# A change to a kernel

A Trainium2 kernel in Tile. Each change is traced through the code before it is run; then its result is given, and at the end why.

## The inputs

From the reference program:

~~~python
D_MODEL = 1024
BATCH = 1
SEQ = 256
DEPTH = 2
GRID_W = 64
CTX_LEN = 256
Q_BLOCK = 128
ROPE_THETA = 10000.0
EPS = 1e-6
NA_HEADS = 4
NA_DH = 64
NA_KH = 8
NA_KW = 16
HY_W = 256
HY_SHORT = 3
HY_BANDS = 16
HY_EMB = 1 + 2 * HY_BANDS
HY_FFN = 64
HY_FAST_DECAY = 0.3
HY_SLOW_DECAY = 1.5
HY_TARGET = 1e-2
GQA_HEADS = 4
GQA_KV = 2
GQA_DH = 64
DIFF_HEADS = 4
DIFF_DH = 32
DIFF_DV = 64
N_BRANCH = 4
BRANCH_W = 256
PEER_HEADS = 8
PEER_NKEYS = 128
PEER_DK = 128
PEER_TOPK = 16
PEER_EXPERTS = PEER_NKEYS * PEER_NKEYS
PEER_CHUNK = 128
NA_W = NA_HEADS * NA_DH
GQA_QW = GQA_HEADS * GQA_DH
GQA_KVW = GQA_KV * GQA_DH
DIFF_QW = DIFF_HEADS * 2 * DIFF_DH
DIFF_VW = DIFF_HEADS * DIFF_DV
_SPLITS = (NA_W, NA_W, NA_W, 3 * HY_W, GQA_QW, GQA_KVW, GQA_KVW, DIFF_QW, DIFF_QW, DIFF_VW, N_BRANCH * D_MODEL)
SPLIT_IDX = tuple(int(s) for s in np.cumsum(_SPLITS)[:-1])
IN_W = int(sum(_SPLITS))
kernel_name = 'hybrid_diffusion_na_hyena_gqa_diff_peer'
~~~

The reference program's inputs, by name, type and shape:

~~~text
x: float32 [1, 256, 1024]
c: float32 [1, 1024]
ctx: float32 [1, 256, 1024]
c_ctx: float32 [1024]
w_mod: float32 [2, 1024, 6144]
b_mod: float32 [2, 6144]
norm1_g: float32 [2, 1024]
norm2_g: float32 [2, 1024]
w_in: float32 [2, 1024, 6912]
na_rpb: float32 [2, 4, 15, 31]
hy_short_w: float32 [2, 3, 768]
hy_short_b: float32 [2, 768]
hy_w1: float32 [2, 33, 64]
hy_b1: float32 [2, 64]
hy_w2: float32 [2, 64, 64]
hy_b2: float32 [2, 64]
hy_w3: float32 [2, 64, 64]
hy_b3: float32 [2, 64]
hy_w4: float32 [2, 64, 512]
hy_freq: float32 [2, 3, 64]
hy_bias: float32 [2, 256]
gqa_qn: float32 [2, 64]
gqa_kn: float32 [2, 64]
diff_lq1: float32 [2, 32]
diff_lk1: float32 [2, 32]
diff_lq2: float32 [2, 32]
diff_lk2: float32 [2, 32]
diff_subln: float32 [2, 64]
w_branch: float32 [2, 4, 256, 1024]
w_out: float32 [2, 1024, 1024]
peer_wq: float32 [2, 1024, 1024]
peer_keys: float32 [2, 8, 2, 128, 64]
peer_u: float32 [2, 16384, 1024]
peer_v: float32 [2, 16384, 1024]
final_g: float32 [1024]
~~~

## The kernel

This version passes the check below. Parts that the changes do not touch are left out, as marked.

~~~python
import math
from contextlib import ExitStack
import numpy as np
import concourse.bass as bass
import concourse.tile as tile
from concourse import mybir
F32 = mybir.dt.float32
F32R = mybir.dt.float32r
U32 = mybir.dt.uint32
I32 = mybir.dt.int32
AF = mybir.ActivationFunctionType
ALU = mybir.AluOpType
AX = mybir.AxisListType
PSUM = bass.MemoryType.PSUM
DRAM = bass.MemoryType.DRAM
P = 128
D = 1024
KD = 8
T = 512
EPS = 1e-6
DEPTH = 2
NU_MOD = 24
NEG = -1e30
TWO_PI = 2.0 * math.pi
C1 = 6.28125
C2 = float(np.float32(TWO_PI - 6.28125))
# ... lines 27 to 32 stand in the diff
CO_C64, CO_S64 = CO_MASK + 256, CO_MASK + 256 + 128
CO_C32, CO_S32 = CO_S64 + 128, CO_S64 + 128 + 64
N_CST = CO_S32 + 64
FO_WIN, FO_ZT, FO_DFT = 0, 1024, 1280
N_FC = FO_DFT + 512
SM_BMOD, SM_G1, SM_G2, SM_FG, SM_SHORT, SM_SUBLN = 0, 48, 56, 64, 72, 96
N_SM = 97
FS_FB, FS_W1, FS_W4 = 0, 6, 6 + 192
# ... lines 41 to 56 stand in the diff
        for i in range(32):
# ... lines 58 to 70 stand in the diff
    c = np.zeros((P, N_CST), f32)
    k = np.zeros((P, N_KEEP), f32)
    x = np.zeros((P, N_FC), f32)
    k[:, CO_ID:CO_ID + 128] = np.eye(P, dtype=f32)
# ... lines 75 to 84 left out
    fwd = np.concatenate([cos, s_nyq], axis=1)
# ... lines 86 to 92 left out
    inv = np.concatenate([ire, iim], axis=0)
# ... lines 94 to 98 left out
    wb = (ww * bands).astype(f32)
# ... lines 100 to 106 left out
    lo = np.clip(col - 8, 0, 48)
# ... lines 108 to 110 left out
    rows, cols = (np.arange(256) // 64).astype(f32), (np.arange(256) % 64).astype(f32)
    for half, oc, os in ((16, CO_C64, CO_S64), (8, CO_C32, CO_S32)):
# ... lines 113 to 119 left out
        c[:, oc:oc + 2 * w4] = np.concatenate(parts_c, 1).reshape(2, P, w4).transpose(1, 0, 2).reshape(P, 2 * w4)
        c[:, os:os + 2 * w4] = np.concatenate(parts_s, 1).reshape(2, P, w4).transpose(1, 0, 2).reshape(P, 2 * w4)
    return k, c, x
def lay_out(i):
    g = {k: np.asarray(v) for k, v in i.items()}
    a = {}
    h = np.concatenate([g['ctx'][0], g['x'][0]], axis=0)
    a['hT'] = h.T.reshape(KD, P, T).transpose(1, 0, 2)
    cc = np.stack([g['c_ctx'], g['c'][0]], axis=1)
    a['cT'] = cc.reshape(KD, P, 2).transpose(1, 0, 2)
    a['cR'] = cc.T
    a['kc'], a['cst'], a['fc'] = constants()
    def cols(w):
        m = w.shape[1] // 128
        return list(w.reshape(KD, P, m, 128).transpose(2, 1, 0, 3).reshape(m, P, 1024))
# ... lines 135 to 150 stand in the diff
            'gate': gates, 'out': cols(g['w_out'][l]), 'wq': cols(g['peer_wq'][l]),
        }
        for k, w in parts.items():
            for m, u in enumerate(w):
                U[l, k, m] = u
        sm = np.zeros((P, N_SM), np.float32)
        sm[:, SM_BMOD:SM_BMOD + 48] = g['b_mod'][l].reshape(48, P).T
        sm[:, SM_G1:SM_G1 + 8] = g['norm1_g'][l].reshape(8, P).T
        sm[:, SM_G2:SM_G2 + 8] = g['norm2_g'][l].reshape(8, P).T
        sm[:, SM_FG:SM_FG + 8] = g['final_g'].reshape(8, P).T
        sw = np.concatenate([g['hy_short_w'][l], g['hy_short_b'][l][None]], axis=0)
        sm[:, SM_SHORT:SM_SHORT + 24] = sw.reshape(4, 6, P).transpose(2, 1, 0).reshape(P, 24)
        sm[:, SM_SUBLN] = np.tile(g['diff_subln'][l], 2)
        SM.append(sm)
        fs = np.zeros((64, N_FS), np.float32)
        fs[:, FS_FB:FS_FB + 3] = g['hy_freq'][l].T
        fs[:, FS_FB + 3:FS_FB + 6] = np.stack([g['hy_b1'][l], g['hy_b2'][l], g['hy_b3'][l]], axis=1)
# ... lines 168 to 170 left out
        fs[:, FS_W4:FS_W4 + 512] = g['hy_w4'][l]
        FS.append(fs)
        RB.append(np.concatenate([g['gqa_qn'][l]] * 4 + [g['gqa_kn'][l]] * 2 + [g['diff_lq1'][l], g['diff_lk1'][l],
# ... lines 174 to 182 stand in the diff
    a['HB'] = np.stack(HB)
    a['keys'] = g['peer_keys'].transpose(0, 2, 4, 1, 3).reshape(DEPTH, P, 1024)
    pad = np.zeros((DEPTH, 4, 15, 127), np.float32)
    pad[..., 48:79] = g['na_rpb'][..., ::-1]
    a['rpb'] = pad
    a['U'] = g['peer_u'].reshape(DEPTH, P, P, KD, P).transpose(0, 2, 4, 3, 1).reshape(DEPTH, P, P, D)
    a['UR'] = g['peer_u'][0]
    a['V'] = g['peer_v'].reshape(DEPTH, P, P, D).transpose(0, 2, 1, 3)
    return {k: np.ascontiguousarray(v) for k, v in a.items()}
def run_all(gen):
    for _ in gen:
        pass
class Filler:
    def __init__(self):
        self.q = []
    def add(self, *gens):
        self.q += gens
    def step(self):
        while self.q:
            try:
                next(self.q[0])
                return True
            except StopIteration:
                self.q.pop(0)
        return False
    def flush(self):
        while self.step():
            pass
    def weave(self, main, per_step):
        due = 0.0
        for _ in main:
            due += per_step
# ... lines 215 to 222 stand in the diff
    keep = ctx.enter_context(tc.tile_pool(name="keep", bufs=1))
    wp = ctx.enter_context(tc.tile_pool(name="wp", bufs=2))
    sml = ctx.enter_context(tc.tile_pool(name="sml", bufs=2))
    psp = ctx.enter_context(tc.tile_pool(name="psp", bufs=1, space=PSUM))
    dr = ctx.enter_context(tc.tile_pool(name="dr", bufs=1, space=DRAM))
    def tap(name, t, c0=0):
        if dbg is not None and name in dbg:
            sp.dma_start(dbg[name][..., c0:], t[..., c0:])
    def mm_tile():
        return psp.tile([P, 512], F32, name="mm", bufs=3)
    def at_tile():
        return psp.tile([P, 512], F32, name="at", bufs=3)
    tick = [0]
    def po_tile():
        tick[0] ^= 1
        return psp.tile([P, 512], F32, name=f"po{tick[0]}")
    order = unit_order()
# ... lines 240 to 258 stand in the diff
            return r
        def split(self, upto):
            while self.split_to < min(upto, len(order)):
# ... lines 262 to 276 stand in the diff
            self.split(self.n + (1 if end else 2))
            if not end:
                self.load(self.n + 3)
            r = self.hl.pop(self.n)
            self.n += 1
            return r
    c0x = ctx.enter_context(ExitStack())
    c0 = c0x.enter_context(tc.tile_pool(name="c0", bufs=1))
    stx = ctx.enter_context(ExitStack())
    start = stx.enter_context(tc.tile_pool(name="start", bufs=1))
    un = Units()
# ... lines 288 to 297 stand in the diff
    s_acc = hT
    ones = keep.tile([P, P], F32, name="ones")
    dve.memset(ones, 1.0)
    epst = keep.tile([P, 1], F32, name="epst")
    dve.memset(epst, EPS)
    act.activation(cT, cT, AF.Silu)
    mods = [keep.tile([P, 48, 2], F32, name=f"mod{l}") for l in range(DEPTH)]
    coefs = [keep.tile([P, 4, KD, 2], F32, name=f"coef{l}") for l in range(DEPTH)]
    SMs = [keep.tile([P, N_SM], F32, name=f"small{l}") for l in range(DEPTH)]
    nh = keep.tile([P, KD, T], F32R, name="nh")
    nl = keep.tile([P, KD, T], F32R, name="nl")
    def transpose(o, i):
        pe.transpose(o, i, ident)
    def mm3(ps, w, x, first, last):
        pe.matmul(ps, w[0], x[0], start=first, stop=False)
        pe.matmul(ps, w[0], x[1], start=False, stop=False)
        pe.matmul(ps, w[1], x[0], start=False, stop=last)
    def rstd_of(dst, raw, inv, m):
        act.activation(dst, raw, AF.Abs_reciprocal_sqrt, bias=epst, scale=inv)
        dve.tensor_scalar(m, raw, inv, EPS, op0=ALU.mult, op1=ALU.add)
# ... lines 318 to 331 stand in the diff
        def sum(self, k):
            pe.matmul(self.ps[:, :self.n], ones, self.sq.pop(k)[:, :self.n], start=(k == 0), stop=(k == KD - 1))
        def result(self):
            n = self.n
            r = self.sqp.tile([P, T], F32, name="n_r", bufs=1)
            rstd_of(r[:, :n], self.ps[:, :n], 1.0 / D, self.sqp.tile([P, T], F32, name="n_t", bufs=1)[:, :n])
            return r
    def norm_apply(r, coef, ia, ib, t0, sqp, tok=None):
        for k in range(KD):
            x = sqp.tile([P, T], F32, name="n_x", bufs=3)
            dve.tensor_tensor(x[:, t0:], hT[:, k, t0:], r[:, :T - t0], op=ALU.mult)
            for s in range(2):
                if 256 * s >= t0:
                    sl = slice(256 * s, 256 * s + 256)
                    act.activation(x[:, sl], x[:, sl], AF.Identity, bias=coef[:, ib, k, s:s + 1],
                                   scale=coef[:, ia, k, s:s + 1])
            if tok is not None:
                if k % 4 == 0:
                    pt = at_tile()
                transpose(pt[:, (k % 4) * 128:(k % 4) * 128 + 128], x[:, :128])
                if k % 4 == 3:
                    act.activation(tok[:, (k - 3) * 128:(k + 1) * 128], pt, AF.Copy)
            act.activation(nh[:, k, t0:], x[:, t0:], AF.Copy)
            dve.tensor_tensor(nl[:, k, t0:], x[:, t0:], nh[:, k, t0:].bitcast(F32), op=ALU.subtract)
    def sine(dst, x, k):
        dve.tensor_scalar(k, x, 1.0 / TWO_PI, MAGIC, op0=ALU.mult, op1=ALU.add)
        dve.tensor_scalar(k, k, MAGIC, None, op0=ALU.subtract)
# ... lines 359 to 361 left out
        act.activation(dst, x, AF.Sin)
    def coef_of(l, u):
        mod, S = mods[l], SMs[l]
        for (o, g, sc, sh) in ((0, SM_G1, 1, 0), (2, SM_G2, 4, 3)):
            if u == 8 * sc + 8:
# ... lines 367 to 398 stand in the diff
    for l in range(DEPTH):
# ... lines 400 to 414 stand in the diff
        q0 = 256 if last else 0
        n = T - q0
        lam_init = 0.8 - 0.6 * math.exp(-0.3 * l)
        S, mod, coef = SMs[l], mods[l], coefs[l]
        with ExitStack() as ex:
            ew = ex.enter_context(tc.tile_pool(name=f"nw{l}", bufs=1))
            if l:
# ... lines 422 to 432 stand in the diff
            un.split(un.n + 1)
            norm_apply(r, coef, 0, 1, 0, ew)
            tap(f"n{l}h", nh.bitcast(F32))
            tap(f"n{l}l", nl.bitcast(F32))
        if l == 0:
            stx.close()
# ... lines 439 to 444 stand in the diff
            cst = mix.tile([P, N_CST], F32, name="cst")
            pool.dma_start(cst, I['cst'])
            spec = mix.tile([P, 5, 256], F32, name="spec")
            def spectra():
                FS, WIN, ZT, hb, fd = k4()[:64, :N_FS], k4(), k1()[:64], k1()[:1], k2()
                pool.dma_start(FS, I['FS'][l])
                pool.dma_start(ZT, I['fc'][:64, FO_ZT:FO_ZT + 256])
                pool.dma_start(WIN, I['fc'][:, FO_WIN:FO_WIN + 1024])
                pool.dma_start(hb, I['HB'][l])
                pool.dma_start(fd, I['fc'][:, FO_DFT:FO_DFT + 512])
                yield
                hs, hx, sk = k1()[:64], k1()[:64], k1()[:64]
# ... lines 457 to 506 left out
            def qk():
                return mix.tile([P, 2, T], F32, name="qk", bufs=4)
            def vt():
                return mix.tile([P, 4, 256], F32, name="v", bufs=3)
            def k4():
                return wk.tile([P, 1024], F32, name="k4", bufs=4)
            def k2():
                return wk.tile([P, 512], F32, name="k2", bufs=6)
            def k1():
                return wk.tile([P, 256], F32, name="k1", bufs=K1)
            LATE, K1 = (2, 8) if l else (2, 5)
            def y_pair():
                return wk.tile([P, 2, T], F32R, name="yh"), wk.tile([P, 2, T], F32R, name="yl")
# ... lines 520 to 523 left out
            def proj_n(ws, tt, ps):
                sl = slice(tt * 128, tt * 128 + 128)
# ... lines 526 to 532 left out
            def proj_na(t):
                for key, t0 in (("q", q0), ("k", 0)):
                    dst = t[key] = qk()
# ... lines 536 to 569 left out
            def proj_gqa(t):
                t["q"], t["k"], t["v"] = qk(), qk(), vt()
                late = []
                for part, nhd in ((0, 4), (1, 2)):
                    dst = t["q"] if part == 0 else t["k"]
                    w = pair('gqa')
                    goff = 0 if part == 0 else 256
                    for tt in range(q0 // 128 if part == 0 else 0, 4):
                        ps = mm_tile()
                        proj_n(w, tt, ps[:, :256])
                        x, sq = k1(), k1()
                        wd = nhd * 64
                        act.activation(x, ps[:, :256], AF.Copy)
                        if part == 1:
                            act.activation(t["v"][:, tt, :128], x[:, 128:], AF.Copy)
                        dve.tensor_tensor(sq[:, :wd], x[:, :wd], x[:, :wd], op=ALU.mult)
# ... lines 586 to 592 stand in the diff
                        if tt >= 2:
                            rope(sq[:, :wd].rearrange("p (h d) -> p h d", d=64), x3, CO_C64, CO_S64, tt - 2, nhd, 16)
                            x = sq
                        if len(late) == LATE:
                            turned(*late.pop(0))
                        late.append((dst, x, tt, nhd // 2))
                        if tt % 2:
                            yield
                for z in late:
                    turned(*z)
                yield
            def proj_diff(t):
# ... lines 605 to 607 left out
                late = []
# ... lines 609 to 652 left out
            def hyena(t, y):
# ... lines 654 to 678 left out
                yh, yl = y["y"] = y_pair()
                for s in range(s0, 2):
                    for c in range(2):
# ... lines 682 to 686 left out
                        sl = slice(s * 256, s * 256 + 256)
# ... lines 688 to 690 left out
            def soft_a(ps, nk, scale, bias=None):
                E = k2()
                st = wk.tile([P, 4], F32, name="at_s", bufs=8)
# ... lines 694 to 717 left out
            def attn(kind, t, y):
                tq, tk, tv = t["q"], t["k"], t["v"]
                yh, yl = y["y"] = y_pair()
                units = [(seg, c, hf, tt) for seg in range(q0 // 256, 2) for c in range(2) for hf in range(2) for tt in range(2)]
                st = {}
# ... lines 723 to 763 left out
                def s3(u):
# ... lines 765 to 774 left out
                    if hf == 1:
                        sl = slice(seg * 256, seg * 256 + 256)
# ... lines 777 to 779 left out
            def diff(t, y):
                dq, dk, dv = t["q"], t["k"], t["v"]
                yh, yl = y["y"] = y_pair()
                units = [(tt, h) for tt in range(q0 // 128, 4) for h in range(4)]
                st = {}
# ... lines 785 to 807 left out
                def s3(u):
                    tt, h = u
                    nk = 256 * (tt // 2 + 1)
                    if h == 0:
                        st["po", tt] = po_tile()
                    po, PT = st["po", tt], st.pop(("PT", u))
# ... lines 814 to 819 left out
                    sq = k1().rearrange("p (h d) -> p h d", d=64)
                    ms = wk.tile([P, 4], F32, name="g_ms")
                    r = wk.tile([P, 4], F32, name="g_r")
# ... lines 823 to 829 stand in the diff
                    tt, h = u
                    if h < 3:
                        return
                    o = st.pop(("o", tt))
                    ps = at_tile()
# ... lines 835 to 838 left out
                    split_to(yh[:, :, tt * 128:(tt + 1) * 128], yl[:, :, tt * 128:(tt + 1) * 128], o2)
                yield from pipeline((s1, s2, s3, s4), units)
            def merge(y, first):
                yh, yl = y["y"]
                for c in range(KD):
                    w = un.next('gate')
                    pg = mm_tile()
                    proj_t(w, pg, q0)
                    sg = k2()
# ... lines 848 to 864 stand in the diff
            def ytap(b, y):
                tap(f"y{l}_{b}h", y["y"][0].bitcast(F32), q0)
                tap(f"y{l}_{b}l", y["y"][1].bitcast(F32), q0)
            fill.add(proj_na(tn))
            fill.weave(spectra(), 0.7)
            fill.flush()
            lam()
            tap(f"naq{l}", tn["q"], q0)
            fill.add(proj_gqa(tg))
            fill.weave(attn("na", tn, ys[0]), 0.35)
            fill.flush()
            tap(f"gq{l}", tg["q"], q0)
            ytap(0, ys[0])
            fill.add(proj_diff(td), merge(ys[0], True))
# ... lines 879 to 897 left out
            up = px.enter_context(tc.tile_pool(name=f"up{l}", bufs=1))
            mtok = None if last else up.tile([P, D], F32, name="mtok")
            with ExitStack() as ex:
                ew = ex.enter_context(tc.tile_pool(name=f"ew2{l}", bufs=2))
                rm = Rms(q0, ew)
                for c in range(KD):
                    w = un.next('out')
                    ps = mm_tile()
                    proj_t(w, ps, q0)
                    if c > 0:
                        rm.sum(c - 1)
                    for s in range(q0 // 256, 2):
                        sl = slice(s * 256, s * 256 + 256)
                        dve.scalar_tensor_tensor(hT[:, c, sl], ps[:, sl], mod[:, 16 + c, s:s + 1], hT[:, c, sl],
                                                 op0=ALU.mult, op1=ALU.add)
# ... lines 913 to 919 stand in the diff
        d0 = q0 + NG * 128
        nd = T - d0
        ND = nd // 128
        NB = nd // 32
        ne, own = NE[l], NE_OWN[l]
        gd = dr.tile([4, NB, P, 32, 32], F32, name=f"gd{l}")
# ... lines 926 to 932 stand in the diff
            return eng.tensor_tensor(lo, r, h.bitcast(F32), op=ALU.subtract)
# ... lines 934 to 941 stand in the diff
            if j >= P:
                return
            w = us.pop(j)
            ps = po_tile()
            for k in range(KD):
                sl = slice(k * 128, k * 128 + 128)
                mm3(ps[:, :nd], (w[0][:, sl], w[1][:, sl]), (nh[:, k, d0:], nl[:, k, d0:]), k == 0, k == KD - 1)
            z = free.pop(0)
# ... lines 950 to 963 left out
        def early(upto):
            while nu[0] < upto:
                u_next()
                yield
        gabuf = up.tile([P, own, nd], F32, name="ga")
        free = list(range(ne))
# ... lines 970 to 980 stand in the diff
                    if e < P:
                        q.append(rows())
                        pool.indirect_dma_start(out=q[-1], out_offset=None, in_=tab,
                                                in_offset=bass.IndirectOffsetOnAxis(ap=gix[:, p, e:e + 1], axis=0))
                    if e < 2:
                        continue
                    e -= 2
                    g = q.pop(0)
                    if p == 0:
                        dve.scalar_tensor_tensor(g, g, 1.0, mtok, op0=ALU.mult, op1=ALU.mult, accum_out=dot[:, e:e + 1])
                    elif e == 0:
                        dve.tensor_scalar(acc, g, dot[:, e:e + 1], None, op0=ALU.mult)
                    else:
                        dve.scalar_tensor_tensor(acc, g, dot[:, e:e + 1], acc, op0=ALU.mult, op1=ALU.add)
                    yield
# ... lines 996 to 1001 stand in the diff
                    transpose(ps[:, k * 128:(k + 1) * 128], acc[:, (4 * h + k) * 128:(4 * h + k + 1) * 128])
                for k in range(4):
                    c = 4 * h + k
                    dve.scalar_tensor_tensor(hT[:, c, :128], ps[:, k * 128:(k + 1) * 128], mod[:, 40 + c, 0:1],
                                             hT[:, c, :128], op0=ALU.mult, op1=ALU.add)
                yield
# ... lines 1008 to 1013 stand in the diff
            iT = tk.tile([P, nd], F32, name="iT")
            jT = tk.tile([P, nd], F32, name="jT")
            gT = tk.tile([P, nd], F32, name="gT")
            KEYS = tk.tile([P, 1024], F32, name="keys")
            pool.dma_start(KEYS, I['keys'][l])
            rep = tk.tile([P, 256], F32, name="rep")
            bits = tk.tile([P, 16], U32, name="bits")
            dve.memset(bits, 15)
            def top16(v, ix, x):
                nn = x.shape[-1]
# ... lines 1024 to 1053 left out
            gp = tx.enter_context(tc.tile_pool(name=f"gp{l}", bufs=2))
# ... lines 1055 to 1057 left out
            def select(i):
# ... lines 1059 to 1075 left out
                sl = gp.tile([P, 2, 8, 16], U32, name="sl", bufs=1)
# ... lines 1077 to 1157 left out
            def both(a, b, na):
                live = True
                for _ in b:
                    for _ in range(na):
                        if live:
                            live = next(a, 0) is None
                    yield
                run_all(a)
# ... lines 1166 to 1168 left out
            def routing():
                first = range(NG, NG + 2)
                for u in range(0, 8, 2):
# ... lines 1172 to 1180 stand in the diff
                for i in range(NG + 1, NT):
                    more = lists((i + 1,), range(8)) if i + 1 < NT else iter(())
                    yield from both(scatter(i - 1, (0,2)), chain(select(i), more), 2)
                end = scatter(NT - 1, (0, 2, 4))
# ... lines 1185 to 1191 stand in the diff
                    yield from select(0)
            for _ in routing():
                fill.step()
            fill.flush()
        with ExitStack() as dx:
            dp = dx.enter_context(tc.tile_pool(name=f"dp{l}", bufs=3))
            accs = [[mm_tile(), at_tile()] for i in range(ND)]
            vs, Ws, G4, vr = {}, {}, {}, {}
            if last:
                fin = dx.enter_context(tc.tile_pool(name="fin", bufs=1))
            def load_v(j):
                if j < P:
                    vr[j] = dp.tile([P, D], F32, name="vr", bufs=2) if j else v0[0]
                    sp.dma_start(vr[j], I['V'][l, j])
# ... lines 1206 to 1210 left out
            def split_v(j):
                if j >= P:
                    return
                if j:
                    h, lo = dp.tile([P, D], F32R, name="vh"), dp.tile([P, D], F32R, name="vl")
                else:
                    h, lo = [x.bitcast(F32R) for x in v0[1:]]
                vs[j] = (h, lo)
                return halves(h, lo, vr.pop(j))
            def gate(j):
                if j >= P:
                    return
                z, ga = gas.pop(j)
                if z < own:
                    free.insert(0, z)
                elif j < 50:
                    free.append(z)
                g = G4[j // 4][:, :, j % 4, :]
                gv = ga.rearrange("p (b t) -> p b t", t=32)
                dve.tensor_tensor(gv, gv, g, op=ALU.mult)
                h = dp.tile([P, nd], F32R, name="Wh", bufs=4)
# ... lines 1232 to 1244 stand in the diff
            load_g(0)
            load_v(1)
            gate(0)
            for j in range(P):
                load_v(j + 2)
                load_g(j + 4)
# ... lines 1251 to 1265 stand in the diff
                    rws = fin.tile([P, 2, D], F32, name="rws")
                    wide = fin.tile([P, 2, P], F32, name="wide", bufs=1)
                    for q in range(2):
                        for hf in range(2):
                            for k in range(4):
                                c = 4 * hf + k
                                col = mod[:, 40 + c, 1:2] if q == 0 else S[:, SM_FG + c:SM_FG + c + 1]
                                dve.tensor_copy(wide[:, k % 2], col.to_broadcast([P, P]))
                                pe.matmul(scr[0][:, k * 128:(k + 1) * 128], wide[:, k % 2], ident, start=True, stop=True)
                                transpose(scr[1][:, k * 128:(k + 1) * 128], hT[:, c, 256 + q * 128:384 + q * 128])
# ... lines 1276 to 1282 stand in the diff
                for i in range(ND):
                    for h in range(2):
                        act.activation(at[i][:, h * 512:(h + 1) * 512], accs[i][h], AF.Copy)
                for c in range(KD):
                    ps = po_tile()
                    for i in range(ND):
                        transpose(ps[:, i * 128:(i + 1) * 128], at[i][:, c * 128:(c + 1) * 128])
                    for s, a, b in ((0, d0, 256), (1, 256, T)):
                        dve.scalar_tensor_tensor(hT[:, c, a:b], ps[:, a - d0:b - d0], mod[:, 40 + c, s:s + 1], hT[:, c, a:b],
                                                 op0=ALU.mult, op1=ALU.add)
            else:
                st = fin.tile([P, 2, 4], F32, name="fst")
                for i in range(2):
                    o = fin.tile([P, D], F32, name="o_out", bufs=2)
                    for h in range(2):
# ... lines 1298 to 1311 stand in the diff
    laid = lay_out(inputs)
    nc = _bacc.Bacc("TRN2", target_bir_lowering=False, num_devices=1)
    arrays, aps = {}, {}
    for name in _INS:
        arrays[f"in_{name}_dram"] = laid[name]
        aps[name] = nc.dram_tensor(f"in_{name}_dram", laid[name].shape, F32, kind="ExternalInput").ap()
    out = nc.dram_tensor("out_0_dram", (1, 256, D), F32, kind="ExternalOutput").ap()
# ... lines 1319 to 1323 left out
~~~

## The check

Each version is built for the chip and then run in the instruction-level simulator with its race detector on. The run must end, and the outputs must be finite and agree with the reference within bounds. A version can fail by a data race, a semaphore race, a deadlock, NaN or inf, wrong values, a read of memory that it has not written, or a refusal by the build. The simulator fills memory that was never written with NaN and refuses most reads of bytes that still belong to an earlier tile. Tile gives a tile its slot at its first write; tiles of one tag take their slots in the order in which the code first writes them, while other ready work may be reordered; a deadlock over slots is found when the kernel is built.

## Change 1, to the kernel above

~~~diff
--- before.py
+++ after.py
@@ -27,6 +27,7 @@
 C3 = float(np.float32(TWO_PI - 6.28125 - float(np.float32(TWO_PI - 6.28125))))
 MAGIC = 12582912.0
 PI_LO = 3.1415925
+RSQRT_BITS = 1597463007.0
 CO_ID, CO_IOTA, N_KEEP = 0, 128, 256
 CO_DFT, CO_IDFT = 0, 1024
 CO_MASK = CO_IDFT + 1024
@@ -41,16 +42,12 @@
 N_FS = FS_W4 + 512
 RB_QK, RB_LAM = 0, 384
 N_RB = 512
-N_MOD, N_MOD1 = 48, 16
-MOD1 = ((0, 8), (8, 32), (32, 40), (40, 48))
+N_MOD, N_MOD1, N_MOD2 = 48, 16, 40
 BRANCHES = (0, 2, 3, 1)
-UW = 1280
+LATE_MOD = [(1, 'modr', u) for u in range(N_MOD)] + [(0, 'modr', u) for u in range(N_MOD2, N_MOD)]
 def unit_order():
-    mod1 = lambda p: [(1, 'mod', u) for u in range(*MOD1[p])]
-    o = [(0, 'mod', u) for u in range(N_MOD1)]
+    o = []
     for l in range(DEPTH):
-        if l:
-            o += mod1(2)
         o += [(l, 'na', i) for i in range(6)]
         o += [(l, 'gqa', i) for i in range(4)]
         o += [(l, 'dif', i) for i in range(6)]
@@ -58,13 +55,12 @@
             if i == 8:
                 o += [(l, 'hyn', i) for i in range(6)]
             o += [(l, 'gate', i)]
-            if l == 0:
+            if l == 0 and N_MOD1 + i < N_MOD2:
                 o += [(0, 'modr', N_MOD1 + i)]
         o += [(l, 'out', i) for i in range(8)]
-        o += mod1(3 if l else 0)
         o += [(l, 'wq', i) for i in range(8)]
         if l == 0:
-            o += mod1(1)
+            o += LATE_MOD
     return o
 def constants():
     f32 = np.float32
@@ -135,16 +131,17 @@
     def rows(w):
         m = w.shape[1] // 256
         return list(w.reshape(2, 4, P, m, 256).transpose(3, 0, 2, 1, 4).reshape(2 * m, P, 1024))
-    U, SM, FS, RB, HB = {}, [], [], [], []
+    U, SM, FS, RB, HB, WB = {}, [], [], [], [], []
     for l in range(DEPTH):
         wi = g['w_in'][l]
         gq = [wi[:, 1536 + 64 * hh:1600 + 64 * hh] for hh in (0, 2, 1, 3)]
-        gates = []
+        gates, wbr = [], []
         for b in BRANCHES:
-            wb = g['w_branch'][l, b].reshape(2, P, 8, 128).transpose(2, 1, 0, 3).reshape(8, P, 256)
-            gates += [np.concatenate(z, axis=1) for z in zip(cols(wi[:, 2816 + D * b:2816 + D * (b + 1)]), wb)]
+            wbr.append(g['w_branch'][l, b].reshape(2, P, 8, 128).transpose(2, 1, 0, 3).reshape(8, P, 256))
+            gates += cols(wi[:, 2816 + D * b:2816 + D * (b + 1)])
+        WB.append(np.concatenate(wbr))
         parts = {
-            'mod': cols(g['w_mod'][l]), 'modr': list(g['w_mod'][l].T.reshape(48, P, D)), 'na': cols(wi[:, 0:512]) + rows(wi[:, 512:768]),
+            'modr': list(g['w_mod'][l].T.reshape(48, P, D)), 'na': cols(wi[:, 0:512]) + rows(wi[:, 512:768]),
             'gqa': rows(np.concatenate(gq + [wi[:, 1792:2048]], axis=1)),
             'dif': rows(np.concatenate([wi[:, 2560:2816], wi[:, 2048:2560]], axis=1)),
             'hyn': cols(np.concatenate([wi[:, 1024:1536], wi[:, 768:1024]], axis=1)),
@@ -174,9 +171,10 @@
                                  g['diff_lq2'][l], g['diff_lk2'][l]]))
         HB.append(g['hy_bias'][l][None])
     order = unit_order()
-    a['W'] = np.zeros((len(order), P, UW), np.float32)
-    for m, k in enumerate(order):
-        a['W'][m, :, :U[k].shape[1]] = U[k]
+    a['W'] = np.stack([U[k] for k in order])
+    a['WB'] = np.stack(WB)
+    m0 = cols(g['w_mod'][0])
+    a['W0'] = np.stack([m0[u] for k in range(0, KD, 2) for u in (k, k + 1, KD + k, KD + k + 1)])
     a['SM'] = np.stack(SM)
     a['FS'] = np.stack(FS)
     a['RB'] = np.stack(RB)
@@ -215,8 +213,9 @@
             while due >= 1.0:
                 self.step()
                 due -= 1.0
-NE_OWN = (5, 20)
-NE = (15, 36)
+NE_OWN = (10, 20)
+NE = (20, 36)
+TAIL = 3
 def body(ctx, tc, I, out, dbg=None):
     nc = tc.nc
     pe, act, dve, pool, sp = nc.tensor, nc.scalar, nc.vector, nc.gpsimd, nc.sync
@@ -240,19 +239,18 @@
     class Units:
         def __init__(self):
             self.n = self.loaded = self.split_to = 0
-            self.raw, self.hl = {}, {}
+            self.raw, self.hl, self.wb = {}, {}, {}
         def load(self, upto):
             while self.loaded < min(upto, len(order)):
                 m = self.loaded
-                w = UW if order[m][1] == 'gate' else 1024
-                if order[m][:2] == (0, 'mod'):
-                    self.raw[m] = start.tile([P, D], F32, name="mw", bufs=8)
-                else:
-                    self.raw[m] = wp.tile([P, UW], F32, name="wraw", bufs=3)[:, :w]
-                sp.dma_start(self.raw[m], I['W'][m][:, :w])
+                self.raw[m] = wp.tile([P, D], F32, name="wraw", bufs=3)
+                sp.dma_start(self.raw[m], I['W'][m])
+                if order[m][1] == 'gate':
+                    self.wb[m] = self.wbp.tile([P, 256], F32, name="wbraw", bufs=3)
+                    sp.dma_start(self.wb[m], I['WB'][order[m][0], order[m][2]])
                 self.loaded += 1
         def plain(self, kind):
-            assert order[self.n][1] == kind and kind[:3] == 'mod'
+            assert order[self.n][1] == kind == 'modr'
             self.load(self.n + 3)
             r = self.raw.pop(self.n)
             self.n += 1
@@ -262,15 +260,20 @@
                 m = self.split_to
                 self.load(m + 1)
                 self.split_to += 1
-                if order[m][1][:3] == 'mod':
+                if order[m][1] == 'modr':
                     continue
                 r = self.raw.pop(m)
-                w = r.shape[-1]
-                h = wp.tile([P, UW], F32R, name="wh", bufs=3)[:, :w]
-                lo = wp.tile([P, UW], F32R, name="wl", bufs=3)[:, :w]
+                h = wp.tile([P, D], F32R, name="wh", bufs=3)
+                lo = wp.tile([P, D], F32R, name="wl", bufs=3)
                 act.activation(h, r, AF.Copy)
                 (pool if order[m][1] == 'wq' else dve).tensor_tensor(lo, r, h.bitcast(F32), op=ALU.subtract)
                 self.hl[m] = (h, lo)
+                if order[m][1] == 'gate':
+                    r = self.wb.pop(m)
+                    h, lo = [self.wbp.tile([P, 256], F32R, name=f"wb{x}", bufs=3) for x in range(2)]
+                    act.activation(h, r, AF.Copy)
+                    dve.tensor_tensor(lo, r, h.bitcast(F32), op=ALU.subtract)
+                    self.hl[m] += (h, lo)
         def next(self, kind):
             assert order[self.n][1] == kind, (order[self.n], kind)
             end = kind == 'wq' and order[self.n][2] == 7
@@ -288,10 +291,14 @@
     fill = Filler()
     cT = keep.tile([P, KD, 2], F32, name="cT")
     sp.dma_start(cT, I['cT'])
-    un.load(1)
+    w0 = {}
+    def load_w0(g):
+        for m in range(4 * g, 4 * g + 4):
+            w0[m] = start.tile([P, D], F32, name="mw", bufs=8)
+            sp.dma_start(w0[m], I['W0'][m])
+    load_w0(0)
     kc = keep.tile([P, N_KEEP], F32, name="kc")
     pool.dma_start(kc, I['kc'])
-    un.load(2)
     ident = kc[:, CO_ID:CO_ID + 128]
     iota = kc[:, CO_IOTA:CO_IOTA + 128]
     hT = keep.tile([P, KD, T], F32, name="hT")
@@ -318,14 +325,25 @@
         dve.tensor_tensor(m, m, dst, op=ALU.mult)
         dve.scalar_tensor_tensor(m, m, -0.5, dst, op0=ALU.mult, op1=ALU.mult)
         dve.scalar_tensor_tensor(dst, m, 1.5, dst, op0=ALU.add, op1=ALU.mult)
+    def rstd_small(dst, raw, inv, m, t):
+        dve.tensor_scalar(m, raw, inv, EPS, op0=ALU.mult, op1=ALU.add)
+        dve.tensor_scalar(t.bitcast(U32), m.bitcast(U32), 1, None, op0=ALU.logical_shift_right)
+        dve.tensor_scalar(dst.bitcast(U32), t.bitcast(U32), -1.0, RSQRT_BITS, op0=ALU.mult, op1=ALU.add)
+        for _ in range(3):
+            dve.tensor_tensor(t, dst, dst, op=ALU.mult)
+            dve.scalar_tensor_tensor(t, t, -0.5, m, op0=ALU.mult, op1=ALU.mult)
+            dve.scalar_tensor_tensor(dst, t, 1.5, dst, op0=ALU.add, op1=ALU.mult)
     def split_to(h, lo, src):
         dve.tensor_copy(h, src)
         dve.tensor_tensor(lo, src, h.bitcast(F32), op=ALU.subtract)
+    def table_for_rstd():
+        act.activation(sml.tile([P, 1], F32, name="early"), epst, AF.Abs_reciprocal_sqrt)
     class Rms:
         def __init__(self, t0, sqp):
             self.t0, self.n, self.sqp, self.k = t0, T - t0, sqp, 0
             self.ps = po_tile()
             self.sq = {}
+            table_for_rstd()
         def square(self, k):
             self.sq[k] = self.sqp.tile([P, T], F32, name="n_sq", bufs=3)
             act.activation(self.sq[k][:, :self.n], hT[:, k, self.t0:], AF.Square)
@@ -367,32 +385,10 @@
                 dve.scalar_tensor_tensor(coefs[l][:, o], mod[:, sc * 8:sc * 8 + 8], 1.0,
                                          S[:, g:g + 8][:, :, None].to_broadcast([P, 8, 2]), op0=ALU.add, op1=ALU.mult)
                 dve.tensor_copy(coefs[l][:, o + 1], mod[:, sh * 8:sh * 8 + 8])
-    def adaln(l, u0, u1):
+    def adaln_row(l, u, w, crow, junk):
         mod, S = mods[l], SMs[l]
-        for u4 in range(u0, u1, 4):
-            ps = mm_tile()
-            m = min(4, u1 - u4)
-            for u in range(u4, u4 + m):
-                w = un.plain('mod')
-                for k in range(KD):
-                    pe.matmul(ps[:2, (u - u4) * 128:(u - u4) * 128 + 128], cT[:, k, :], w[:, k * 128:(k + 1) * 128],
-                              start=(k == 0), stop=(k == KD - 1))
-                if u % 2:
-                    yield
-            row = sml.tile([2, 512], F32, name="row", bufs=2)
-            act.activation(row[:, :m * 128], ps[:2, :m * 128], AF.Copy)
-            pt = mm_tile()
-            for j in range(m):
-                pe.transpose(pt[:, 2 * j:2 * j + 2], row[:, j * 128:(j + 1) * 128], ident[:2, :2])
-            dve.tensor_tensor(mod[:, u4:u4 + m], pt[:, :2 * m].rearrange("p (j s) -> p j s", s=2),
-                              S[:, SM_BMOD + u4:SM_BMOD + u4 + m][:, :, None].to_broadcast([P, m, 2]), op=ALU.add)
-            coef_of(l, u4 + m)
-        yield
-    def adaln_row(l, u, crow, junk):
-        mod, S = mods[l], SMs[l]
-        w = un.plain('modr')
         for s in range(2):
-            dve.scalar_tensor_tensor(w if s else junk, w, 1.0, crow[:, s], op0=ALU.mult, op1=ALU.mult,
+            dve.scalar_tensor_tensor(w if s else junk, w, 1.0, crow[s], op0=ALU.mult, op1=ALU.mult,
                                      accum_out=mod[:, u, s:s + 1])
         dve.tensor_scalar(mod[:, u], mod[:, u], S[:, SM_BMOD + u:SM_BMOD + u + 1], None, op0=ALU.add)
         coef_of(l, u + 1)
@@ -400,15 +396,41 @@
         pool.dma_start(SMs[l], I['SM'][l])
     for k in range(KD):
         sp.dma_start(hT[:, k], I['hT'][:, k])
-        if k % 2:
-            un.load(un.loaded + 1)
-    un.load(N_MOD1 + 2)
+    for g in range(1, 4):
+        load_w0(g)
+        un.load(g)
     crow = c0.tile([P, 2, D], F32, name="crow")
     junk = c0.tile([P, D], F32, name="junk")
     sp.dma_start(crow, bass.AP(tensor=I['cR'].tensor, offset=I['cR'].offset, ap=[[0, P], [D, 2], [1, D]]))
     for s in range(2):
         act.activation(crow[:, s], crow[:, s], AF.Silu)
-    fill.add(adaln(0, 0, N_MOD1))
+    crow_d = dr.tile([P, 2, D], F32, name="crow_d")
+    sp.dma_start(crow_d, crow)
+    def adaln_first():
+        halves = lambda x: x.rearrange("p (a k) s -> p a k s", a=2)
+        S, coef = SMs[0], coefs[0]
+        for g in range(4):
+            ps = mm_tile()
+            for m in range(4):
+                w = w0.pop(4 * g + m)
+                for k in range(KD):
+                    pe.matmul(ps[:2, m * 128:m * 128 + 128], cT[:, k, :], w[:, k * 128:(k + 1) * 128],
+                              start=(k == 0), stop=(k == KD - 1))
+            row = sml.tile([2, 512], F32, name="row", bufs=2)
+            act.activation(row, ps[:2], AF.Copy)
+            pt = at_tile()
+            for m in range(4):
+                pe.transpose(pt[:, 2 * m:2 * m + 2], row[:, m * 128:(m + 1) * 128], ident[:2, :2])
+            v = slice(2 * g, 2 * g + 2)
+            m2 = halves(mods[0][:, :N_MOD1])[:, :, v]
+            dve.tensor_tensor(m2, pt[:, :8].rearrange("p (a k s) -> p a k s", a=2, k=2),
+                              S[:, SM_BMOD:SM_BMOD + 16].rearrange("p (a k) -> p a k", a=2)[:, :, v][..., None].to_broadcast([P, 2, 2, 2]),
+                              op=ALU.add)
+            dve.scalar_tensor_tensor(coef[:, 0, v], m2[:, 1], 1.0, S[:, SM_G1 + 2 * g:SM_G1 + 2 * g + 2][:, :, None].to_broadcast([P, 2, 2]),
+                                     op0=ALU.add, op1=ALU.mult)
+            dve.tensor_copy(coef[:, 1, v], m2[:, 0])
+            yield
+    fill.add(adaln_first())
     h_src = I['hT']
     for l in range(DEPTH):
         last = l == DEPTH - 1
@@ -422,11 +444,9 @@
                 h_src = dr.tile([P, KD, T], F32, name="hspill")
                 sp.dma_start(h_src, hT)
             rm = Rms(0, ew)
-            if l:
-                fill.add(adaln(1, *MOD1[2]))
+            fill.step()
             for k in range(KD):
                 rm.square(k)
-                fill.step()
                 rm.sum(k)
             r = rm.result()
             fill.flush()
@@ -439,6 +459,7 @@
         with ExitStack() as mx:
             mix = mx.enter_context(tc.tile_pool(name=f"mix{l}", bufs=1))
             wk = mx.enter_context(tc.tile_pool(name=f"wk{l}", bufs=2))
+            un.wbp = mix
             R = mix.tile([P, N_RB], F32, name="rows")
             rb = I['RB'][l]
             pool.dma_start(R, bass.AP(tensor=rb.tensor, offset=rb.offset, ap=[[0, P], [1, N_RB]]))
@@ -586,7 +607,7 @@
                         ms = wk.tile([P, 4], F32, name="g_ms")
                         r = wk.tile([P, 4], F32, name="g_r")
                         dve.tensor_reduce(ms[:, :nhd], sq[:, :wd].rearrange("p (h d) -> p h d", d=64), axis=AX.X, op=ALU.add)
-                        rstd_of(r[:, :nhd], ms[:, :nhd], 1.0 / 64, wk.tile([P, 4], F32, name="g_t")[:, :nhd])
+                        rstd_small(r[:, :nhd], ms[:, :nhd], 1.0 / 64, *[wk.tile([P, 4], F32, name=f"g_t{z}")[:, :nhd] for z in range(2)])
                         x3 = x[:, :wd].rearrange("p (h d) -> p h d", d=64)
                         dve.tensor_tensor(x3, x3, r[:, :nhd][:, :, None].to_broadcast([P, nhd, 64]), op=ALU.mult)
                         dve.tensor_tensor(x[:, :wd], x[:, :wd], R[:, goff:goff + wd], op=ALU.mult)
@@ -823,7 +844,7 @@
                     act.activation(o, po[:, :256].rearrange("p (h d) -> p h d", d=64), AF.Copy)
                     dve.tensor_tensor(sq, o, o, op=ALU.mult)
                     dve.tensor_reduce(ms, sq, axis=AX.X, op=ALU.add)
-                    rstd_of(r, ms, 1.0 / 64, wk.tile([P, 4], F32, name="g_t"))
+                    rstd_small(r, ms, 1.0 / 64, *[wk.tile([P, 4], F32, name=f"g_t{z}") for z in range(2)])
                     dve.tensor_tensor(o, o, r[:, :, None].to_broadcast([P, 4, 64]), op=ALU.mult)
                     st["o", tt] = o
                 def s4(u):
@@ -848,17 +869,19 @@
                     act.activation(sg[:, q0:], pg[:, q0:], AF.Sigmoid)
                     pp = mm_tile()
                     for k in range(2):
-                        o = slice(1024 + k * 128, 1152 + k * 128)
-                        mm3(pp[:, q0:], (w[0][:, o], w[1][:, o]), (yh[:, k, q0:], yl[:, k, q0:]), k == 0, k == 1)
+                        o = slice(k * 128, k * 128 + 128)
+                        mm3(pp[:, q0:], (w[2][:, o], w[3][:, o]), (yh[:, k, q0:], yl[:, k, q0:]), k == 0, k == 1)
                     if first:
                         dve.tensor_tensor(s_acc[:, c, q0:], sg[:, q0:], pp[:, q0:], op=ALU.mult)
                     else:
                         dve.tensor_tensor(sg[:, q0:], sg[:, q0:], pp[:, q0:], op=ALU.mult)
                         dve.tensor_tensor(s_acc[:, c, q0:], s_acc[:, c, q0:], sg[:, q0:], op=ALU.add)
-                    if l == 0:
-                        adaln_row(0, mod_next[0], crow, junk)
+                    if order[un.n][1] == 'modr':
+                        adaln_row(0, mod_next[0], un.plain('modr'), (crow[:, 0], crow[:, 1]), junk)
                         mod_next[0] += 1
-                    yield
+                    if c % 2:
+                        yield
+                        yield
             mod_next = [N_MOD1]
             tn, tg, td, th = {}, {}, {}, {}
             ys = [{} for _ in range(4)]
@@ -913,7 +936,6 @@
                     rm.square(c)
                 rm.sum(KD - 1)
                 tap(f"hmid{l}", hT)
-                run_all(adaln(1, *MOD1[3 if last else 0]))
                 norm_apply(rm.result(), coef, 2, 3, q0, ew, mtok)
         NT = n // 128
         NG = 0 if last else 1
@@ -926,7 +948,7 @@
         us, ur, gas = {}, {}, {}
         def load_u(j):
             if j < P:
-                ur[j] = wp.tile([P, UW], F32, name="wraw", bufs=3)[:, :D]
+                ur[j] = wp.tile([P, D], F32, name="wraw", bufs=3)
                 sp.dma_start(ur[j], I['U'][l, j])
         def halves(h, lo, r, eng=dve):
             act.activation(h, r, AF.Copy)
@@ -934,8 +956,8 @@
         def split_u(j):
             if j >= P:
                 return
-            h = wp.tile([P, UW], F32R, name="wh", bufs=3)[:, :D]
-            lo = wp.tile([P, UW], F32R, name="wl", bufs=3)[:, :D]
+            h = wp.tile([P, D], F32R, name="wh", bufs=3)
+            lo = wp.tile([P, D], F32R, name="wl", bufs=3)
             halves(h, lo, ur.pop(j), pool if j < own else dve)
             us[j] = (h, lo)
         def u_mm(j):
@@ -970,11 +992,11 @@
         h2 = dr.tile([P, KD, T], F32, name=f"h2_{l}")
         sp.dma_start(h2, hT)
         hflat = hT.rearrange("p k t -> p (k t)")
+        hT_back = []
         def gather():
             rows = lambda: up.tile([P, D], F32, name="grow", bufs=3)
             gix, gw = gsel
             dot = up.tile([P, P], F32, name="gdot")
-            acc = up.tile([P, D], F32, name="gacc")
             for p, tab in ((0, I['UR']), (1, I['V'][l].rearrange("j i d -> (j i) d"))):
                 q = []
                 for e in range(P + 2):
@@ -996,6 +1018,7 @@
                 if p == 0:
                     act.activation(dot, dot, AF.Gelu)
                     dve.tensor_tensor(dot, dot, gw, op=ALU.mult)
+            assert hT_back
             for h in range(2):
                 ps = po_tile()
                 for k in range(4):
@@ -1008,6 +1031,7 @@
         gsel = None
         if NG:
             gsel = up.tile([P, 2, P], I32, name="gix"), up.tile([P, P], F32, name="gw")
+            acc = up.tile([P, D], F32, name="gacc")
         gath = gather() if NG else iter(())
         with ExitStack() as tx:
             tk = tx.enter_context(tc.tile_pool(name=f"tk{l}", bufs=1))
@@ -1172,9 +1196,6 @@
                     queries(u)
                     queries(u + 1)
                     if u == 6:
-                        if not last:
-                            un.load(un.n + 2)
-                            fill.add(adaln(l + 1, *MOD1[1]))
                         fill.add(early(own))
                     yield from lists(first, (u, u + 1))
                 yield from select(NG)
@@ -1185,7 +1206,7 @@
                 others = lists((0,), range(8)) if NG else iter(())
                 for z, _ in enumerate(end):
                     next(others, 0)
-                    if z == 4:
+                    if z == 8:
                         fill.add(early(ne))
                     yield
                 if NG:
@@ -1232,13 +1253,30 @@
                 lo = dp.tile([P, nd], F32R, name="Wl", bufs=4)
                 halves(h, lo, ga)
                 Ws[j] = (h, lo)
-            def v_mm(j):
-                v, w = vs.pop(j), Ws.pop(j)
-                for i in range(ND):
+            def v_mm(js, i, hs):
+                for j in js:
+                    v, w = vs[j], Ws[j]
                     for a, b in ((0, 0), (0, 1), (1, 0)):
-                        for h in range(2):
+                        for h in hs:
                             pe.matmul(accs[i][h], w[a][:, i * 128:(i + 1) * 128], v[b][:, h * 512:(h + 1) * 512],
                                       start=j == 0 and a + b == 0, stop=j == P - 1 and a == 1)
+            def mod_rows():
+                junk = dp.tile([P, D], F32, name="junk", bufs=1)
+                for s, x in enumerate((mtok, acc)):
+                    sp.dma_start(x, crow_d[:, s])
+                q = []
+                for m in range(len(LATE_MOD) + 2):
+                    if m < len(LATE_MOD):
+                        assert order[un.n] == LATE_MOD[m]
+                        q.append(up.tile([P, D], F32, name="grow", bufs=3))
+                        sp.dma_start(q[-1], I['W'][un.n])
+                        un.n += 1
+                        un.loaded = un.split_to = un.n
+                    if m >= 2:
+                        ml, _, u = LATE_MOD[m - 2]
+                        adaln_row(ml, u, q.pop(0), (mtok, acc), junk)
+                        yield
+            mrows = mod_rows() if not last else iter(())
             v0 = [up.tile([P, D], F32, name="grow", bufs=3) for _ in range(3)]
             load_v(0)
             split_v(0)
@@ -1251,15 +1289,16 @@
                 while nu[0] < min(P, j + own + (ne - own) * max(0, 64 - j) // 64) and free:
                     u_next()
                 gate(j + 1)
-                if j == 100:
+                if j == 80:
                     assert all(z < own for z, _ in gas.values())
                     sp.dma_start(hT[:, :, q0:], h2[:, :, q0:])
+                    hT_back.append(j)
                 late = split_v(j + 1)
-                v_mm(j)
-                if NG and j < P - 1:
-                    with tc.issue_after(late.ins):
-                        for _ in range(3 if j % 4 == 0 else 2):
-                            next(gath, 0)
+                if j < P - TAIL:
+                    for i in range(ND):
+                        v_mm((j,), i, range(2))
+                if last and j == 116:
+                    table_for_rstd()
                 if last and j == 108:
                     scr = [mm_tile(), at_tile()]
                     htok = fin.tile([P, 2, D], F32, name="htok")
@@ -1276,7 +1315,26 @@
                             sl = slice(hf * 512, hf * 512 + 512)
                             act.activation(rws[:, q, sl], scr[0], AF.Copy)
                             act.activation(htok[:, q, sl], scr[1], AF.Copy)
+                if NG and j < P - 1:
+                    with tc.issue_after(late.ins):
+                        for _ in range(2 + (j % 4 > 0)):
+                            if next(gath, 0) is not None:
+                                break
+                        else:
+                            continue
+                        for _ in range(2 + j%2):
+                            next(mrows, 0)
+            end = range(P - TAIL, P)
+            if last:
+                v_mm(end, 0, range(2))
+                for h in range(2):
+                    v_mm(end, 1, (h,))
+            else:
+                for h in range(2):
+                    for i in range(ND):
+                        v_mm(end, i, (h,))
             run_all(gath)
+            run_all(mrows)
             if not last:
                 un.load(un.n + 2)
                 at = [up.tile([P, D], F32, name="grow", bufs=3) for i in range(ND)]
@@ -1298,14 +1356,17 @@
                         sl = slice(h * 512, h * 512 + 512)
                         dve.tensor_tensor(o[:, sl], accs[i][h], rws[:, 0, sl], op=ALU.mult)
                         dve.tensor_tensor(htok[:, i, sl], htok[:, i, sl], o[:, sl], op=ALU.add)
-                    act.activation(o, htok[:, i], AF.Square, accum_out=st[:, i, 0:1])
+                        act.activation(o[:, sl], htok[:, i, sl], AF.Square, accum_out=st[:, i, h:h + 1])
+                    dve.tensor_tensor(st[:, i, 0:1], st[:, i, 0:1], st[:, i, 1:2], op=ALU.add)
                     rstd_of(st[:, i, 3:4], st[:, i, 0:1], 1.0 / D, st[:, i, 2:3])
-                    dve.scalar_tensor_tensor(o, htok[:, i], st[:, i, 3:4], rws[:, 1], op0=ALU.mult, op1=ALU.mult)
-                    sp.dma_start(out[0, i * 128:(i + 1) * 128, :], o)
+                    for h in range(2):
+                        sl = slice(h * 512, h * 512 + 512)
+                        dve.scalar_tensor_tensor(o[:, sl], htok[:, i, sl], st[:, i, 3:4], rws[:, 1, sl], op0=ALU.mult, op1=ALU.mult)
+                        sp.dma_start(out[0, i * 128:(i + 1) * 128, sl], o[:, sl])
         px.close()
         tap(f"mod{l}", mod)
         tap(f"hout{l}", hT)
-_INS = ['hT', 'cT', 'cR', 'kc', 'cst', 'fc', 'W', 'SM', 'FS', 'RB', 'HB', 'keys', 'rpb', 'U', 'UR', 'V']
+_INS = ['hT', 'cT', 'cR', 'kc', 'cst', 'fc', 'W', 'WB', 'W0', 'SM', 'FS', 'RB', 'HB', 'keys', 'rpb', 'U', 'UR', 'V']
 def kernel(**inputs):
     import concourse.bacc as _bacc
     from concourse.bass_utils import run_bass_kernel_spmd as _run
~~~

### Trace

1. Hunks in order.
 - Constants: `RSQRT_BITS`, `N_MOD2` = 40, `LATE_MOD` (56 entries). `unit_order` drops 'mod', limits layer-0 'modr' beside gates, and appends `LATE_MOD` after layer 0's 'wq'.
 - `lay_out`: W is all 1024 wide; new WB and W0.
 - `NE` (20, 36), `NE_OWN` (10, 20), `TAIL` = 3.
 - `Units`: tags wraw/wh/wl shrink to [P, 1024]; new wbraw/wb0/wb1 in `mix`.
 - Start: `load_w0`, tag mw. New `rstd_small` and `table_for_rstd`.
 - `adaln` is removed; `adaln_row` takes w. New `crow_d` in DRAM and `adaln_first`.
 - `merge`: w[2], w[3], conditional modr, two yields per two c.
 - `halves` tiles narrowed; `hT_back`; `acc` moved out of `gather`.
 - Routing: late fill at z == 8.
 - V phase: `v_mm(js, i, hs)`, `mod_rows`, hT restored at j == 80, gather rate changed, tail matmuls regrouped, final output split in halves.

2. Host layout. W0 is stacked for k = 0, 2, 4, 6 as (k, k+1, 8+k, 9+k). In `adaln_first`, group g fills pt columns (a, k, s), and `m2` selects columns {2g, 2g+1} of both halves. For g = 1 that is mod columns 2, 3, 10, 11, which match units 2, 3, 10, 11. `coef[:, 0, v]` takes `m2[:, 1]` (scale) and `coef[:, 1, v]` takes `m2[:, 0]` (shift), as `coef_of` does. `fill.flush()` stands before `norm_apply`, so the coefficients are written before use. Closed.

3. Start loads. Tag mw has 8 slots and 16 tiles. Tiles 8 to 15 wait for the matmuls of tiles 0 to 7. Those matmuls need `cT`, loaded first on sp, and mm tiles. Could the DMA queue block what frees the slots? The SM loads are on `pool` and hT is before `load_w0(2)`. `un.load(g)` fills at most 3 wraw slots. No cycle.

4. Gate units. `self.wbp` is set to `mix` at the start of each layer's mixing block. The first gate unit stands 16 units after the first 'na', so a lookahead of 3 never reaches it before that assignment. `next` returns four tiles, and `mm3` in `merge` uses w[2] and w[3], [P, 256] with columns 0 to 255. WB[l, i] has i = 0 to 31, matching `np.concatenate(wbr)`. The nine new KiB in mix (9 × 1024 B) equal the nine taken from wp.

5. `rstd_small`. The shift halves m's bits, and the next line forms 1597463007 minus that in fp32. The Trainium skill's page on DVE scalar operands says logical shifts are exact on the 32-bit lane. The subtraction rounds by tens of units out of 2^30, a tiny relative error in the seed. Three Newton steps from about 3 % give about 1e-3, 5e-6, then fp32 rounding. m is at least EPS. No bad values here.

6. Slots of `free`, layer 0: own = 10, ne = 20, nd = 384. Ten slots of 384 floats need 3840 of hT's 4096 per partition, if `hflat` holds them (that line is left out). Does `assert all(z < own ...)` at j = 80 hold? The lookahead is own + (ne-own)*(64-j)//64. From j = 64 it is 10, so before a new allocation fewer than 10 are live and an own slot, inserted at the front, is popped. Slots above own are taken last around j = 57, u about 68, gated before 80. For layer 1 the last is no later than j = 56, u = 77, gated at iteration 76. The assert holds.

7. `assert hT_back` in `gather`. The generator yields 128 times for p = 0 and 128 for p = 1, then reaches the assert on call 257. The rate is 2 at j%4 == 0 and otherwise 3, so 11 per four trips. Through j = 79 that is 220 calls. `hT_back.append(j)` happens at j = 80, before that trip's calls. Call 257 comes near j = 93. The assert passes.

8. Which mod columns are read there? The tail of `gather` is
 `dve.scalar_tensor_tensor(hT[:, c, :128], ps[:, k * 128:(k + 1) * 128], mod[:, 40 + c, 0:1], ...)`
 with c = 0 to 7 and `mod` = `mods[0]`: columns 40 to 47. Who writes them? `adaln_first` writes columns 0 to 15 only.

9. `merge` in layer 0 starts from `mod_next = [N_MOD1]` = 16. It calls `adaln_row` only where `order[un.n][1] == 'modr'`. `unit_order` puts such a unit behind gate i only if `N_MOD1 + i < N_MOD2`: i = 0 gives 16, i = 23 gives 39, i = 24 gives 40 and fails. So gates 24 to 31 have no modr unit and merge writes 16 to 39. Before the change all 32 gates carried one, covering 16 to 47.

10. The rest is `LATE_MOD`: entries 0 to 47 are (1, 'modr', 0..47) and entries 48 to 55 are (0, 'modr', 40..47). Only `mod_rows` consumes it. Can it run before the tail of `gather`? The loop is `if next(gath, 0) is not None: break` with `else: continue`. A live gather yields None, so no break happens and `continue` skips the mrows loop. The break needs an exhausted gather, which is call 259, after both tail yields. `run_all(mrows)` also follows `run_all(gath)`. Moreover mod_rows overwrites `mtok` and `acc`, which gather still reads. So every write of mods[0][:, 40:48] is issued after all eight gather reads. Tile then orders the write behind the read; it does not move it ahead.

11. Could omitted lines write those columns? `adaln_row` has a new signature and omitted lines are unchanged, so an old-style call there would not fit, and old coverage was complete from merge alone. `mods[l]` comes from `keep` without a memset, and keep is the first pool opened and stays open, so those bytes hold nothing written. The tile has its slot from the earlier columns, so the build has no reason to object on that ground.

12. Remaining places. `v_mm` in the tail keeps each bank's chain in order: start only at j == 0, stop at j == 127 with a == 1. Three vh/vl slots hold 125 to 127, and Wh/Wl have 4. Layer 0 uses 3 mm + 3 at + 2 po = 8 banks, unchanged. `crow_d` is written after Silu and read as a tracked DRAM tile. The final halves sum st columns 0 and 1 before `rstd_of`; columns 2 and 3 are separate. The wraw tile preloaded for LATE_MOD[0] at wq 6 is merely unused. Added space near layer 0's V phase is 7680 + 4096 − 9216 = 2560 B; the total cannot be formed from the printed lines.

13. Weighing. The read of `mods[0][:, 40:48, 0]` around j = 93 of layer 0 precedes its only writer on every schedule. The simulator fills such bytes with NaN, so hT's first 128 tokens would turn NaN as a consequence and E is the near alternative. The first event is the read of never-written memory. Space and data races rank well below.

Verdict before the run: it reads memory that it has not written, or goes out of bounds (chance of passing: 4 in 100).

### Result

The version read memory that it had not written, or went out of bounds.

~~~text
RuntimeError: Attempt to read data for sbuf tensor mod0_93 (id: 15) accessed memory that's uninitialized
~~~

## Trying a fix

Steps 8 to 10 found it: the uninitialized `mod0_93` is `mods[0]`, whose columns 40 to 47 `gather` reads before `mod_rows` can run. `N_MOD2` at 40 postponed them; `acc` forces `mod_rows` after `gather`, so `merge` must write them, while layer 1's 48 rows stay late.

~~~diff
--- before.py
+++ after.py
@@ -43,5 +43,5 @@
 RB_QK, RB_LAM = 0, 384
 N_RB = 512
-N_MOD, N_MOD1, N_MOD2 = 48, 16, 40
+N_MOD, N_MOD1, N_MOD2 = 48, 16, 48
 BRANCHES = (0, 2, 3, 1)
 LATE_MOD = [(1, 'modr', u) for u in range(N_MOD)] + [(0, 'modr', u) for u in range(N_MOD2, N_MOD)]
~~~

All 32 layer-0 gates now carry a 'modr' unit, so `merge` writes columns 16 to 47 before the expert phase, and `LATE_MOD` keeps the 48 layer-1 rows. The unit count and every tile stay the same; the prefetch pattern of gates 0 to 23 merely extends to 31. The risk left is a fault behind the first one: the late rows through `mtok` and `acc`, or the regrouped tail matmuls, which the stopped run likely never reached. Chance of passing: 85 in 100.

The patched version passed the check.

The pass confirms the cause and the patch cures it: `merge` again writes columns 40 to 47 before `gather` reads them. It gives up the late placement of eight layer-0 rows, and the second list in `LATE_MOD` is now empty. That `merge` "must" write them is too strong: the tail of `gather` could instead follow `mod_rows`, with `acc` saved first (not run). "Every tile" holds for tags and sizes only: the eight rows now pass through `wraw` tiles instead of `grow` tiles. The late layer-1 rows and regrouped tail matmuls also got through; the patched version was not run on a chip.

## Why change 1 failed

A value must be written before its first reader in program order; a producer issued later cannot supply it, since Tile orders that write behind the read. The message names only the tile; the columns and the order come from the code, and the patch changes nothing but which producer writes those columns. A chip would be harmed: the code scales the expert output of the first 128 tokens by whatever those bytes hold (not run).

The trace in hindsight. Steps 8 to 10 decided it, and step 13 named the right read. Recounted: gates 24 to 31 carried no unit, 220 calls are made through j = 79, and call 257 falls at j = 93.

Step 6 is false where it says "Slots above own are taken last around j = 57, u about 68". The formula that gives its layer-1 figures needs a lookahead of at least own + 2. In layer 0 that means j at most 51 and u at most 62. The assertion still holds. The sum in step 12 is also slightly short: it leaves out the two small `early` tiles that `table_for_rstd` adds to `sml`.

Steps 6 and 12 rested partly on left-out lines: `hflat`'s use and the space total. The pass of the patched version settles, for the build and the simulator, the doubts on space, `rstd_small` and the regrouped tail matmuls, since it keeps them.

To carry over. When a change moves the writing of part of a tile from an early producer to a late one, list every reader of that part and follow the program order, through generator steps where there are any, to see whether the late producer comes before the first read.
